# A change to a kernel

A Trainium2 kernel in raw Bass. Each change is traced through the code before it is run; then its result is given, and at the end why.

## The inputs

From the reference program:

~~~python
D_MODEL = 1024
BATCH = 1
SEQ = 256
DEPTH = 2
CHUNK = 64
N_A = DEPTH // 2
N_B = DEPTH - N_A
N_DENSE = (DEPTH + 1) // 2
N_MOE = DEPTH // 2
CONV_WIDTH = 31
HEAD_DIM = 64
N_HEADS = D_MODEL // HEAD_DIM
N_KV_HEADS = 4
GROUP = N_HEADS // N_KV_HEADS
WINDOW_CHUNKS = 2
NUM_BUCKETS = 32
MAX_DISTANCE = 128
D_FF = 2816
N_EXPERTS = 8
TOP_K = 2
D_FF_EXPERT = 3584
EPS = 1e-6
kernel_name = "yoco_conformer_swa_sink_moe"
_drawn_inputs = setup_inputs
def setup_inputs(seed: int = 0) -> dict:
    key = jax.random.key(seed)
    ks = jax.random.split(key, 32)
    f32 = jnp.float32
    def nrm(k, shape, fan_in):
        return jax.random.normal(k, shape, f32) * (fan_in ** -0.5)
    def gain(k, shape):
        return jnp.ones(shape, f32) + 0.01 * jax.random.normal(k, shape, f32)
    def small(k, shape, scale=0.01):
        return scale * jax.random.normal(k, shape, f32)
    D = D_MODEL
    return {
        "x": jax.random.normal(ks[0], (BATCH, SEQ, D), f32),
        "norm_mix_g": gain(ks[1], (DEPTH, D)),
        "norm_ffn_g": gain(ks[2], (DEPTH, D)),
        "conv_pw1_w": nrm(ks[3], (N_A, D, 2 * D), D),
        "conv_pw1_b": small(ks[4], (N_A, 2 * D)),
        "conv_dw_w": nrm(ks[5], (N_A, CONV_WIDTH, D), CONV_WIDTH),
        "conv_dw_b": small(ks[6], (N_A, D)),
        "conv_ln_g": gain(ks[7], (N_A, D)),
        "conv_ln_b": small(ks[8], (N_A, D)),
        "conv_pw2_w": nrm(ks[9], (N_A, D, D), D),
        "conv_pw2_b": small(ks[10], (N_A, D)),
        "kv_norm_g": gain(ks[11], (D,)),
        "w_k": nrm(ks[12], (D, N_KV_HEADS * HEAD_DIM), D),
        "w_v": nrm(ks[13], (D, N_KV_HEADS * HEAD_DIM), D),
        "w_q": nrm(ks[14], (N_B, D, N_HEADS * HEAD_DIM), D),
        "attn_sinks": small(ks[15], (N_B, N_HEADS), 0.5),
        "w_o": nrm(ks[16], (N_B, N_HEADS * HEAD_DIM, D), N_HEADS * HEAD_DIM),
        "rel_bias": small(ks[17], (NUM_BUCKETS, N_HEADS), 0.5),
        "ffd_w_gate": nrm(ks[18], (N_DENSE, D, D_FF), D),
        "ffd_w_up": nrm(ks[19], (N_DENSE, D, D_FF), D),
        "ffd_w_down": nrm(ks[20], (N_DENSE, D_FF, D), D_FF),
        "moe_router_w": nrm(ks[21], (N_MOE, D, N_EXPERTS), D),
        "moe_router_b": small(ks[22], (N_MOE, N_EXPERTS)),
        "moe_w_gate": nrm(ks[23], (N_MOE, N_EXPERTS, D, D_FF_EXPERT), D),
        "moe_w_up": nrm(ks[24], (N_MOE, N_EXPERTS, D, D_FF_EXPERT), D),
        "moe_w_down": nrm(ks[25], (N_MOE, N_EXPERTS, D_FF_EXPERT, D), D_FF_EXPERT),
        "final_norm_g": gain(ks[26], (D,)),
    }
def setup_inputs(seed=0):
    import zlib
    import numpy as np
    out = dict(_drawn_inputs(seed))
    spreads = {}
    factors = {'kv_norm_g': 8.0,
     'attn_sinks': 64.0,
     'final_norm_g': 31.468,
     'conv_ln_b': 2.895,
     'moe_router_b': 8.0}
    for name, (base, spread) in spreads.items():
        noise = np.random.default_rng([zlib.crc32(name.encode()), seed]).standard_normal(out[name].shape)
        drawn = base * np.exp(spread * noise) if base else spread * noise
        out[name] = __import__('jax').numpy.asarray(drawn.astype(out[name].dtype))
    for name, factor in factors.items():
        out[name] = (out[name] * factor).astype(out[name].dtype)
    return out
~~~

## The kernel

This version passes the check below. Parts that the changes do not touch are left out, as marked.

~~~python
import math
from contextlib import ExitStack
import numpy as np
import concourse.bass as bass
from concourse import mybir
P = 128
S = 256
D = 1024
TT = S // P
DC = D // P
HALF = 512
CONV = 31
# ... lines 13 to 42 left out
CV_MIX0, CV_MIX1, CV_FFN0, CV_FFN1, CV_KV, CV_PW1B, CV_DWB, CV_LNG, CV_LNB, CV_ROWS = (0, 8, 16, 24, 32, 40, 56, 64, 72,
# ... lines 44 to 51 left out
def spread(ap, dim, n):
    shape = list(ap.shape)
    shape[dim] = n
    return ap.broadcast_to(shape)
# ... lines 56 to 60 left out
def expert_units():
# ... lines 62 to 65 left out
    return [(kind, b, part) for kind, b in order for part in range(2)]
# ... lines 67 to 76 left out
def trunk(nc, x, norm_mix_g, norm_ffn_g, conv_pw1_w, conv_pw1_b, conv_dw_w, conv_dw_b, conv_ln_g,
# ... lines 78 to 81 left out
    with ctx:
        def sb(name, shape, dt=F32):
            return ctx.enter_context(nc.sbuf_tensor(name, shape, dt))
        def sem(name):
            return ctx.enter_context(nc.semaphore(name))
# ... lines 87 to 89 left out
        both = sb("both", [P, 2 * CHUNK + 2 * DC * S], F32R)
# ... lines 91 to 106 left out
        X = sb("X", [P, TT, D])
        R1 = sb("R1", [P, 2048])
        R2 = sb("R2", [P, DC * (S + CONV - 1)])
        R3 = sb("R3", [P, 3136])
        ident = sb("ident", [P, P])
        ones = sb("ones", [P, P])
        cv = sb("cv", [P, CV_ROWS])
# ... lines 114 to 131 left out
        PB = [ctx.enter_context(nc.psum_tensor(f"bank{b}", [P, HALF], F32)) for b in range(8)]
# ... lines 133 to 135 left out
        hT = R1[:, :].rearrange("p (k s) -> p k s", k=DC)
        hTb = both[:, CHUNK:CHUNK + 2 * DC * S].rearrange("p (k a s) -> p k a s", k=DC, a=2)
        hTh, hTl = hTb[:, :, 0, :], hTb[:, :, 1, :]
        upad = R2[:, :].rearrange("p (k s) -> p k s", k=DC)
        sq = R2[:, 0:2048].rearrange("p (k s) -> p k s", k=DC)
        dw = R3[:, 2816:3072].rearrange("p (k w) -> p k w", k=DC)
        rows = R3[:, 0:1024]
        pw2_bias = R3[:, 0:1024]
        cvrows = R3[0:CV_ROWS, 1024:1152]
        sig = R3[:, 1024:1536].rearrange("p (b s) -> p b s", b=2)
        vA = R3[:, 1536:1536 + DVE_CHUNKS * S].rearrange("p (k s) -> p k s", k=DVE_CHUNKS)
        vB = R1[:, 0:PE_CHUNKS * S].rearrange("p (k s) -> p k s", k=PE_CHUNKS)
        taps = prob[:, :, :, :, :].rearrange("p b t h k -> p (b t h) k")
        ln_std = R1[:, 1024:1280]
        ln_rstd = R1[:, 1280:1536]
        diag = R3[:, 2560:2816].rearrange("p (t c) -> p t c", t=TT)
        onehot = R3[0:BUCKETS, 1152:1152 + DELTAS]
        relb = R3[0:BUCKETS, 1344:1344 + HEADS]
        bias_rows = small[0:HEADS, 0:DELTAS]
        facth = ath[:, :, :].rearrange("p (c t) s -> p c (t s)", c=2)
        factl = atl[:, :, :].rearrange("p (c t) s -> p c (t s)", c=2)
        def fact_parts(i):
# ... lines 158 to 163 stand in the diff
        KTg = KT[:, CHUNK:].rearrange("p (j a s) -> p j a s", j=2, a=2)
        VB = R3[:, 1088:2112].rearrange("p (c d) -> p c d", c=4)
        probT = R1[:, :].rearrange("p (b t h q) -> p b t h q", b=2, t=TT, h=GROUP)
        softm = small[:, 0:192].rearrange("p (g v t h) -> p g v t h", g=KV_HEADS, v=6, t=TT)
        xgh = both[:, 2 * CHUNK + 2 * D:2 * CHUNK + 3 * D].rearrange("p (k s) -> p k s", k=DC)
# ... lines 169 to 172 left out
        act = R3[:, 0:512]
        iota = R3[:, 2816:3072]
        tri = R3[:, 2368:2496]
        iota_i = R3[:, 2112:2368].bitcast(I32)
# ... lines 177 to 207 left out
        stored = sem("stored")
        consts = sem("consts")
        cv_T = sem("cv_T")
        cv_ready = sem("cv_ready")
        squares = sem("squares")
# ... lines 213 to 219 stand in the diff
        glu_ready = sem("glu_ready")
        tap_act = sem("tap_act")
        tap_used = sem("tap_used")
        dwT = sem("dwT")
        v_ready = sem("v_ready")
# ... lines 225 to 232 left out
        x_upd = sem("x_upd")
# ... lines 234 to 236 left out
        fsum_ready = sem("fsum_ready")
# ... lines 238 to 293 left out
        h_high = sem("h_high")
        h_low = sem("h_low")
# ... lines 296 to 335 left out
        def tokens(ap, t):
            return ap[..., t * P:(t + 1) * P]
        def x_bank(t, half):
            return PB[2 * t + half]
        def xT_bank(k):
            return PB[4 + k // 2][:, (k % 2) * S:(k % 2 + 1) * S]
# ... lines 342 to 349 left out
        def _(sp):
# ... lines 351 to 357 left out
            for t in range(TT):
                sp.dma_start(X[:, t, :], x[0, t * P:(t + 1) * P, :]).then_inc(x_in[t], 16)
# ... lines 360 to 371 left out
            gate = ffd_w_gate[0].rearrange("(k p) f -> p k f", p=P)
            up = ffd_w_up[0].rearrange("(k p) f -> p k f", p=P)
            down = ffd_w_down[0].rearrange("(k p) f -> p k f", p=P)
            for n, (kind, i) in enumerate(dense_units()):
                if kind == "g":
                    load(U_FFD + n, gate[:, :, F_BLOCK * i:F_BLOCK * (i + 1)], 8)
                elif kind == "u":
# ... lines 379 to 392 left out
            def load_pass(i, e):
                for u, (kind, b, part) in enumerate(expert_units()):
# ... lines 395 to 414 left out
            sp.dma_start(gF, spread(final_norm_g.rearrange("(a d) -> a d", a=1), 0, P)).then_inc(gf_in, 16)
            for t in range(TT):
                for half in range(2):
                    cols = slice(half * HALF, (half + 1) * HALF)
                    sp.wait_ge(final_ready, 2 * t + half + 1)
                    sp.dma_start(out[0, t * P:(t + 1) * P, cols], X[:, t, cols]).then_inc(stored, 16)
            sp.wait_ge(stored, 16 * 2 * TT)
        @block.gpsimd
        def _(pool):
            pool.memset(ident[:, :], 0.0).then_inc(consts, 1)
            pool.memset(ones[:, :], 1.0 / D).then_inc(consts, 1)
            pool.memset(mhalf[:, :], -0.5).then_inc(consts, 1)
            pool.memset(eps[:, :], EPS).then_inc(consts, 1)
            pool.memset(upad[:, :, 0:CONV - 1], 0.0).then_inc(consts, 1)
            pool.wait_ge(consts, 5)
            pool.affine_select(out=ident[:, :], in_=ident[:, :], compare_op=ALU.not_equal, fill=1.0, base=0,
                               pattern=[[-1, P]], channel_multiplier=1).then_inc(consts, 1)
# ... lines 432 to 438 left out
            pool.dma_start(pw2_bias, spread(conv_pw2_b, 0, P)).then_inc(pw2b_in, 16)
            pool.dma_start(sinks[:, :], spread(attn_sinks, 0, P)).then_inc(late_in, 16)
            pool.dma_start(rb[:, :], spread(moe_router_b, 0, P)).then_inc(late_in, 16)
            pool.dma_start(rw[:, :, :], moe_router_w[0].rearrange("(k p) e -> p k e", p=P)).then_inc(router_in, 16)
            pool.dma_start(gB[:, :], spread(norm_ffn_g[1:2, :], 0, P)).then_inc(router_in, 16)
            pool.wait_ge(bias_row, 1)
            pool.dma_start(scratch, spread(small[0:HEADS, 0:DELTAS].rearrange("h (a d) -> h a d", a=1), 1, CHUNK))\
# ... lines 446 to 449 left out
            pool.memset(ones[:, :], 1.0).then_inc(consts, 1)
            for t in range(TT):
                root(2, t)
            pool.wait_ge(xT_done, 3 * 4)
            pool.iota(iota_i, pattern=[[1, S]], base=0, channel_multiplier=0).then_inc(consts, 1)
            pool.iota(slot_i[:, :], pattern=[[-P, 2]], base=0, channel_multiplier=1).then_inc(slot_count, 1)
            pool.memset(tri, 1.0).then_inc(consts, 1)
            pool.wait_ge(consts, 9)
            pool.affine_select(out=tri, in_=tri, compare_op=ALU.is_gt, fill=0.0, base=0,
                               pattern=[[1, P]], channel_multiplier=-1).then_inc(consts, 1)
# ... lines 460 to 475 left out
            for g in range(KV_HEADS):
                pool.wait_ge(rden_ready, g + 1)
                for t in range(TT):
                    pool.tensor_tensor(prob[:, g % 2, t], prob[:, g % 2, t],
                                       spread(softm[:, g, 5, t, :].rearrange("p (h a) -> p h a", a=1), 2, BAND),
                                       ALU.mult).then_inc(prob_ready, 1)
# ... lines 482 to 485 left out
            for t in range(TT):
                pool.wait_ge(x_upd, B_X + 2 * (t + 1))
                pool.tensor_tensor(hn[:, t, :], X[:, t, :], gB[:, :], ALU.mult).then_inc(hn_ready, 1)
                root(3, t)
            pool.wait_ge(gains_ready, 1)
            for t in range(TT):
                pool.tensor_scalar(first[:, t, :], first[:, t, :], g1[:, t:t + 1], None, ALU.mult)
                ins = pool.tensor_scalar(second[:, t, :], second[:, t, :], g2[:, t:t + 1], None, ALU.mult)
# ... lines 494 to 500 left out
            for t in range(TT):
                pool.tensor_scalar(hn[:, t, :], hn[:, t, :], rstd[:, 3, t:t + 1], None, ALU.mult).then_inc(hn_scaled, 1)
# ... lines 503 to 505 left out
            for t, part in enumerate((0, 1, 0)):
                pool.dma_start(sum_rows[t * P:(t + 1) * P, :], X[:, part, :]).then_inc(sums_begun, 16)
# ... lines 508 to 526 left out
            for t in range(TT):
                pool.dma_start(X[:, t, :], sum_rows[t * P:(t + 1) * P, :]).then_inc(x_back[t], 16)
# ... lines 529 to 531 left out
        def _(sa):
            vectors = [(CV_MIX0, norm_mix_g.rearrange("l (k p) -> (l k) p", p=P)),
                       (CV_FFN0, norm_ffn_g.rearrange("l (k p) -> (l k) p", p=P)),
# ... lines 535 to 541 left out
            def norm_square(n, t, junk):
                if n == 0:
                    sa.wait_ge(x_in[t], 16)
                else:
                    sa.wait_ge(x_upd, 4 * (n - 1) + 2 * (t + 1))
                sa.activation(junk[:, t * D:(t + 1) * D], X[:, t, :], ACT.Square,
                              accum_out=ss[:, n, t:t + 1]).then_inc(squares, 1)
            def norm_squares(n, junk):
                for t in range(TT):
                    norm_square(n, t, junk)
            def norm_out(n, dst, gain):
                for k in (0, 1, 4, 5):
                    sa.wait_ge(xT_done, 4 * n + k // 2 + 1)
                    sa.mul(dst[:, k, :], xT_bank(k), cv[:, gain + k:gain + k + 1]).then_inc(hT_act, 1)
            norm_squares(0, R1)
# ... lines 557 to 559 left out
            def make_taps(some):
                for m, (c, w) in some:
                    if m >= DIAGS:
                        sa.wait_ge(tap_used, m - DIAGS + 1)
                    sa.mul(taps[:, m % DIAGS, :], ident[:, :], dw[:, c, w:w + 1]).then_inc(tap_act, 1)
            for c in range(DC):
# ... lines 566 to 568 left out
                elif c == 4:
# ... lines 570 to 573 left out
                sa.activation(sig[:, c % 2, :], PB[2 + c // 2 % 2][:, (c % 2) * S:(c % 2 + 1) * S], ACT.Sigmoid,
                              bias=cv[:, CV_PW1B + DC + c:CV_PW1B + DC + c + 1]).then_inc(sig_ready, 1)
            def taps_to(c):
                return SHARED_TAPS + CONV * (c - DVE_CHUNKS)
            def conv_out(c):
                sa.wait_ge(tap_used, taps_to(c))
                sa.activation(v_chunk(c), PB[4 + c - DVE_CHUNKS][:, 0:S], ACT.Identity,
                              bias=cv[:, CV_DWB + c:CV_DWB + c + 1]).then_inc(v_act, 1)
# ... lines 582 to 589 left out
            for t in range(TT):
                for part, (lo, hi) in enumerate(((0, DVE_CHUNKS), (DVE_CHUNKS, DC))):
                    sa.wait_ge(vc_ready, 2 * t + part + 1)
                    sa.activation(tokens(sq[:, lo:hi, :], t), tokens(vA if part == 0 else vB, t),
# ... lines 594 to 599 left out
            for t in range(TT):
                for c in range(DC):
                    sa.wait_ge(vn_ready, 2 * t + (1 if c < DVE_CHUNKS else 2))
                    sa.activation(tokens(sq[:, c, :], t), tokens(v_chunk(c), t), ACT.Silu,
                                  bias=cv[:, CV_LNB + c:CV_LNB + c + 1],
                                  scale=cv[:, CV_LNG + c:CV_LNG + c + 1]).then_inc(s_ready, 1)
            def high_parts(n, later=0):
                for h in range(2):
                    if n >= U_MOE or half_no(n, h) >= SPLITS:
                        sa.wait_ge(halves_used, later * PASS_HALVES + (half_no(n, h) - SPLITS + 1))
                    if h == 0:
                        landed(sa, n, later)
                    sa.copy(wh[:, place(n, h), :], ring_half(n, h)).then_inc(wh_ready, 1)
            def norm_high(n, dst, gain):
# ... lines 614 to 619 stand in the diff
                sa.wait_ge(fact_ready, i + 1)
# ... lines 621 to 628 stand in the diff
                    sa.wait_ge(fact_ready, i - 1)
# ... lines 630 to 636 stand in the diff
                    sa.copy(frest[:, i % 2, 1, c, :], PB[6 + c][:, S:]).then_inc(frest_ready, 1)
                if 0 < i < FB - 1:
                    high_parts(dense_at["g", i + 1])
                fact_high(i)
                if i + 1 < FB:
                    high_parts(dense_at["u", i + 1])
            high_parts(dense_at["d", FB - 1])
            high_parts(U_KV)
            norm_squares(2, R1)
            norm_high(2, hTh, CV_KV)
# ... lines 647 to 653 stand in the diff
            for a in range(2):
                sa.copy(KTg[64 * a:64 * a + 64, :, 1, :],
                        PB[0][64:128, :].rearrange("p (j s) -> p j s", j=2)).then_inc(k_evicted, 1)
            sa.wait_ge(v_evicted, 3)
            sa.copy(VB[:, 1:4:2, :], PB[1][:, :].rearrange("p (c d) -> p c d", c=2)).then_inc(v_evicted, 1)
            high_parts(U_Q + 1)
            def queries(g):
                product_done(sa, U_Q + g)
                sa.mul(QT[:, 2 * g:2 * g + 2, :], q_bank(g)[:, :], HD ** -0.5).then_inc(q_ready, 1)
# ... lines 663 to 670 left out
            def probs_T(g):
                for t in range(TT):
                    sa.wait_ge(pT_done, TT * g + t + 1)
                    sa.copy(probT[:, g % 2, t], PB[own_bank(g) + t][:, :]).then_inc(pT_act, 1)
# ... lines 675 to 693 left out
            def router_in_T(t):
                sa.wait_ge(hrT_done, t + 1)
                sa.copy(tokens(hrT[:, 0:4, :], t), PB[4 + 2 * t][:, :].rearrange("p (k s) -> p k s", k=4))\
                    .then_inc(hrT_act, 1)
            def token_high(t):
                sa.wait_ge(hn_ready, t + 1)
                sa.wait_ge(rstd_ready, 3 * TT + t + 1)
                sa.mul(hnh[:, t, :], hn[:, t, :], rstd[:, 3, t:t + 1]).then_inc(hnh_ready, 1)
            norm_square(3, 0, R1)
            router_in_T(0)
            norm_square(3, 1, R1)
# ... lines 705 to 710 left out
            def take_rows():
                for half in range(2):
                    sa.wait_ge(rows_done, half + 1)
                    sa.copy(xg_rows[:, half * HALF:(half + 1) * HALF], PB[5 + half][:, :]).then_inc(rows_ready, 1)
            def take_xg(i):
                for q in range(2):
                    sa.wait_ge(gathered, 2 * i + q + 1)
                    sa.copy(xgh[:, 4 * q:4 * q + 4, :], PB[5 + q][:, :].rearrange("p (k s) -> p k s", k=4))\
                        .then_inc(xgh_ready, 1)
            def split_high(i, kind, b):
                for part in range(2):
                    high_parts(expert_at[kind, b, part], i)
# ... lines 723 to 725 left out
            def act_high(i, b):
                sa.wait_ge(actT_done, i * EB + (b + 1))
                sa.copy(ath[:, :, :], PB[2][:, :].rearrange("p (j s) -> p j s", j=4)).then_inc(ath_ready, 1)
            def expert_pass(i, last):
# ... lines 730 to 736 left out
                sa.copy(gate_now[:, :], slot_sums[:, 2:3]).then_inc(gate_moved, 1)
                if last:
                    sa.wait_ge(place_done, 1)
                    sa.copy(placeT[:, :], PB[7][:, 0:S]).then_inc(place_ready, 1)
# ... lines 741 to 754 left out
                for half in range(2):
                    cols = slice(half * HALF, (half + 1) * HALF)
                    if last:
                        sa.mul(yh[:, cols], PB[3 + half][:, :], gate_now[:, 0:1]).then_inc(y_high, 1)
                    else:
                        sa.mul(y_rows[:, cols], PB[3 + half][:, :], gate_now[:, 0:1]).then_inc(y_ready, 1)
# ... lines 761 to 772 left out
            for t in range(TT):
                sa.wait_ge(x_final, t + 1)
                sa.activation(R1[:, t * D:(t + 1) * D], X[:, t, :], ACT.Square,
                              accum_out=ss[:, 4, t:t + 1]).then_inc(squares, 1)
        @block.tensor
        def _(pe):
            used = [0]
            def consume(ins):
                used[0] += 1
                ins.then_inc(units_used, 1)
            def keep_busy(bank, n):
                for _ in range(n):
                    pe.matmul(PB[bank][:, 0:P], ident[:, :], ident[:, :], start=True, stop=True)
            pe.wait_ge(consts, 6)
# ... lines 787 to 792 stand in the diff
                    for k in range(DC):
                        mm = pe.matmul(xT_bank(k)[:, t * P:(t + 1) * P], X[:, t, k * P:(k + 1) * P], diag[:, t, :],
                                       start=True, stop=True)
                        if t == TT - 1 and k % 2:
                            mm.then_inc(xT_done, 1)
            def h_ready(n, k):
                pe.wait_ge(hT_dve if k // 2 % 2 else hT_act, 4 * n + k // 4 * 2 + k % 2 + 1)
            norm_T(0)
            pe.wait_ge(taps_in, 32)
            for c in range(DC):
                mm = pe.transpose(PB[3][:, 32 * c:32 * c + CONV], rows[32:32 + CONV, c * P:(c + 1) * P],
                                  ident[32:32 + CONV, 32:32 + CONV])
# ... lines 805 to 824 left out
            def add_to_mean(chunks):
                for c in chunks:
# ... lines 827 to 830 left out
                    mm = pe.matmul(PB[7][:, 0:S], ones[:, :], v_chunk(c), start=(c == 0), stop=(c == DC - 1))
# ... lines 832 to 844 left out
            keep_busy(1, 10)
            for t in range(TT):
                for c in range(DC):
                    pe.wait_ge(sq_ready, 2 * t + (1 if c < DVE_CHUNKS else 2))
                    mm = pe.matmul(PB[3 - t][:, 0:P], ones[:, :], tokens(sq[:, c, :], t), start=(c == 0),
                                   stop=(c == DC - 1))
                mm.then_inc(var_done, 1)
# ... lines 852 to 857 stand in the diff
                    w = slot(U_PW2 + k // 2).rearrange("p (k f) -> p k f", k=2)
                    for half in range(2):
                        mm = pe.matmul(x_bank(t, half)[:, :], tokens(sq[:, k, :], t),
                                       w[:, k % 2, half * HALF:(half + 1) * HALF], start=(k == 0),
                                       stop=(k == DC - 1))
                    if t == TT - 1 and k % 2:
# ... lines 864 to 870 stand in the diff
                return mm
            def parts(n, h, cols):
                return wh[:, place(n, h), cols], wl[:, place(n, h), cols]
            def column_product(n, banks, act_parts, ready):
                for h in range(2):
# ... lines 876 to 884 left out
            def row_product(n, banks, act_parts, first, last):
# ... lines 886 to 888 left out
                for h, t in order:
# ... lines 890 to 898 left out
                    elif last and h == 1:
                        mm.then_inc(tile_done, 1)
            def wide_product(n, banks, ready):
                for h in range(2):
                    split_done(pe, n, h)
                    for q in range(4):
                        k = 4 * h + q
                        ready(k)
                        for c in range(2):
                            wide, narrow = parts(n, h, slice(q * S + c * P, q * S + (c + 1) * P))
                            pe.matmul(banks[c][:, :], wide, hTb[:, k, :, :].rearrange("p a s -> p (a s)"),
# ... lines 910 to 925 stand in the diff
                if i == 0:
                    pe.wait_ge(x_upd, A_X)
                row_product(dense_at["d", i], x_bank, fact_parts(i), i == 0, i == FB - 1)
            dense_in(0)
            for i in range(1, FB):
                dense_in(i)
                dense_out(i - 1)
            dense_out(FB - 1)
# ... lines 934 to 940 stand in the diff
                    if t == 0 and k % 4 == 0:
                        split_done(pe, U_KV + 1, k // 4)
                    mm = three_passes(PB[1][:, t * S:(t + 1) * S], (tokens(hTh[:, k, :], t), tokens(hTl[:, k, :], t)),
                                      parts(U_KV + 1, k // 4, slice(k % 4 * S, (k % 4 + 1) * S)),
                                      k == 0, k == DC - 1)
            mm.then_inc(halves_used, 2)
            def query_product(g):
                if g >= 2:
                    pe.wait_ge(q_ready, g - 1)
                elif g == 1:
# ... lines 951 to 972 left out
            def values(g):
                for t in range(TT):
                    pe.wait_ge(prob_ready, TT * g + t + 1)
                    for r in range(GROUP):
                        mm = pe.transpose(PB[own_bank(g) + t][:, r * P:(r + 1) * P], prob[:, g % 2, t, r, :], ident[:, :])
# ... lines 978 to 989 left out
            def out_product(j):
# ... lines 991 to 994 left out
                row_product(U_O + j, x_bank, (hTh[:, 2 * j:2 * j + 2, :], hTl[:, 2 * j:2 * j + 2, :]), j == 0,
# ... lines 996 to 1012 left out
            for t in range(TT):
                pe.wait_ge(x_upd, B_X + 2 * (t + 1))
                for k in range(DC):
                    mm = pe.transpose(PB[4 + 2 * t + k // 4][:, k % 4 * P:(k % 4 + 1) * P], X[:, t, k * P:(k + 1) * P],
                                      ident[:, :])
                mm.then_inc(hrT_done, 1)
                if t == 0:
                    keep_busy(0, 3)
# ... lines 1021 to 1028 left out
            keep_busy(3, 11)
            pe.wait_ge(mask_ready, 1)
            pe.wait_ge(consts, 10)
            pe.matmul(PB[2][:, 0:E], tri, mask[:, 0, :], start=True, stop=True)
            pe.matmul(PB[2][:, E:2 * E], tri, mask[:, 1, :], start=True, stop=False)
            pe.matmul(PB[2][:, E:2 * E], ones[:, :], mask[:, 0, :], start=False, stop=True).then_inc(rank_done, 1)
            pe.matmul(PB[3][:, 0:E], ones[:, :], mask[:, 0, :], start=True, stop=False)
            pe.matmul(PB[3][:, 0:E], ones[:, :], mask[:, 1, :], start=False, stop=True).then_inc(counts_done, 1)
            keep_busy(7, 4)
# ... lines 1038 to 1053 left out
            def gather_T(i, begun):
                for q in range(2):
                    begun(q)
                    for k in range(4):
                        ch = (4 * q + k) * P
                        mm = pe.transpose(PB[5 + q][:, k * P:(k + 1) * P], xg_rows[:, ch:ch + P], ident[:, :])
                    mm.then_inc(gathered, 1)
            def expert_in(i, kind, b):
                bank = PB[0 if kind == "g" else 1]
                if b:
                    pe.wait_ge(sil_ready if kind == "g" else act_ready, i * EB + b)
                for part in range(2):
                    n = expert_at[kind, b, part]
                    if kind == "g" and b == 0:
# ... lines 1068 to 1100 left out
            def transpose_act(i, b):
                pe.wait_ge(act_ready, i * EB + (b + 1))
                for j in range(4):
                    mm = pe.transpose(PB[2][:, j * P:(j + 1) * P], act[:, j * P:(j + 1) * P], ident[:, :])
# ... lines 1105 to 1114 left out
            def expert_pass(i, last):
                if last:
                    for t in range(TT):
                        mm = pe.transpose(PB[7][:, t * P:(t + 1) * P], pick[:, t, :].bitcast(F32), ident[:, :])
# ... lines 1119 to 1155 left out
        def _(ve):
            chain = [0]
            def link(ins):
                chain[0] += 1
                ins.then_inc(dve, 1)
                ve.wait_ge(dve, chain[0])
            def mean_square(n, t):
                ve.wait_ge(squares, TT * n + t + 1)
                ve.tensor_scalar(ms[:, n, t:t + 1], ss[:, n, t:t + 1], 1.0 / D, EPS, ALU.mult, ALU.add)\
                    .then_inc(ms_ready, 1)
            def root_done(n, t):
                ve.wait_ge(rstd_ready, TT * n + t + 1)
            def scale_diag(n, t):
                root_done(n, t)
                ve.tensor_scalar(diag[:, t, :], ident[:, :], rstd[:, n, t:t + 1], None, ALU.mult)\
                    .then_inc(diag_ready, 1)
            def norm_out(n, dst, gain):
                for k in (2, 3, 6, 7):
                    ve.wait_ge(xT_done, 4 * n + k // 2 + 1)
                    ve.tensor_scalar(dst[:, k, :], xT_bank(k), cv[:, gain + k:gain + k + 1], None, ALU.mult)\
                        .then_inc(hT_dve, 1)
            def add_mix(n, t):
                if t == 0:
                    ve.wait_ge(tile_done, n)
                else:
                    product_done(ve, (U_FFD, U_KV, U_MOE)[n - 1] - 1)
                for half in range(2):
                    xs = X[:, t, half * HALF:(half + 1) * HALF]
                    ve.tensor_tensor(xs, x_bank(t, half)[:, :], xs, ALU.add).then_inc(x_upd, 1)
            mean_square(0, 0)
            mean_square(0, 1)
            ve.wait_ge(cv_T, 1)
            ve.tensor_copy(cv[:, :], PB[0][:, 0:CV_ROWS]).then_inc(cv_ready, 1)
            ve.wait_ge(consts, 6)
            scale_diag(0, 0)
            scale_diag(0, 1)
# ... lines 1192 to 1199 left out
            ve.wait_ge(xT_done, 4)
            for t in range(TT):
                ve.tensor_tensor(X[:, t, :], X[:, t, :], pw2_bias, ALU.add).then_inc(x_biased, 1)
            ve.wait_ge(cv_ready, 2)
            def glu(c):
                ve.wait_ge(sig_ready, c + 1)
                ve.scalar_tensor_tensor(out=upad[:, c, CONV - 1:], in0=PB[c // 2 % 2][:, (c % 2) * S:(c % 2 + 1) * S],
                                        scalar=cv[:, CV_PW1B + c:CV_PW1B + c + 1], in1=sig[:, c % 2, :],
                                        op0=ALU.add, op1=ALU.mult).then_inc(glu_ready, 1)
            def conv_tap(c, w):
                v = v_chunk(c)
                if w == 0:
                    ins = ve.tensor_scalar(v, upad[:, c, 0:S], dw[:, c, 0:1], cv[:, CV_DWB + c:CV_DWB + c + 1],
                                           ALU.mult, ALU.add)
                else:
                    ins = ve.scalar_tensor_tensor(out=v, in0=upad[:, c, w:w + S], scalar=dw[:, c, w:w + 1], in1=v,
                                                  op0=ALU.mult, op1=ALU.add)
# ... lines 1217 to 1222 left out
            for m, (c, w) in enumerate(vector_taps()):
# ... lines 1224 to 1227 left out
                elif c == DVE_CHUNKS and w == SHARED_TAPS:
# ... lines 1229 to 1239 left out
            for t in range(TT):
                mean = tokens(PB[7], t).rearrange("p (a s) -> p a s", a=1)
                ve.tensor_tensor(tokens(vA, t), tokens(vA, t), spread(mean, 1, DVE_CHUNKS), ALU.subtract)\
                    .then_inc(vc_ready, 1)
                ve.tensor_tensor(tokens(vB, t), tokens(vB, t), spread(mean, 1, PE_CHUNKS), ALU.subtract)\
                    .then_inc(vc_ready, 1)
            for t in range(TT):
                ve.wait_ge(std_ready, t + 1)
                link(ve.reciprocal(tokens(ln_rstd, t), tokens(ln_std, t)))
                r = tokens(ln_rstd, t).rearrange("p (a s) -> p a s", a=1)
                ve.wait_ge(vc_ready, 2 * t + 2)
                ve.tensor_tensor(tokens(vA, t), tokens(vA, t), spread(r, 1, DVE_CHUNKS), ALU.mult)\
                    .then_inc(vn_ready, 1)
                ve.tensor_tensor(tokens(vB, t), tokens(vB, t), spread(r, 1, PE_CHUNKS), ALU.mult)\
                    .then_inc(vn_ready, 1)
            def low_parts(n, later=0):
                for h in range(2):
                    ve.wait_ge(wh_ready, later * PASS_HALVES + (half_no(n, h) + 1))
                    ve.tensor_tensor(wl[:, place(n, h), :], ring_half(n, h), wh[:, place(n, h), :].bitcast(F32),
                                     ALU.subtract).then_inc(wl_ready, 1)
            norm_parts = [0]
            def norm_low(high_part, low_part, gain):
                for k in range(DC):
                    if k % 2 == 0:
                        norm_parts[0] += 2
                        ve.wait_ge(h_high, norm_parts[0])
                    ve.scalar_tensor_tensor(out=low_part[:, k, :], in0=xT_bank(k), scalar=cv[:, gain + k:gain + k + 1],
                                            in1=high_part[:, k, :].bitcast(F32), op0=ALU.mult,
                                            op1=ALU.subtract).then_inc(h_low, 1)
            ve.wait_ge(router_in, 32)
            ve.tensor_tensor(rw[:, :, :], rw[:, :, :],
                             spread(cv[:, CV_FFN1:CV_FFN1 + DC].rearrange("p (k a) -> p k a", a=1), 2, E),
                             ALU.mult).then_inc(rwg_ready, 1)
            ve.wait_ge(late_in, 32)
            ve.tensor_scalar(nsinks[:, :], sinks[:, :], -1.0, None, ALU.mult).then_inc(nsinks_ready, 1)
# ... lines 1275 to 1285 stand in the diff
                    ve.wait_ge(frest_ready, 4 * i + c + 1)
# ... lines 1287 to 1297 stand in the diff
                                 ALU.mult).then_inc(fact_ready, 1)
                if 0 < i < FB - 1:
                    low_parts(dense_at["g", i + 1])
                ve.wait_ge(facth_ready, i + 1)
                ve.tensor_tensor(fact_parts(i)[1], fact[:, i % 2], fact_parts(i)[0].bitcast(F32), ALU.subtract)\
                    .then_inc(factl_ready, 1)
# ... lines 1304 to 1307 left out
            for t in range(TT):
                add_mix(2, t)
                mean_square(2, t)
                scale_diag(2, t)
            norm_low(hTh, hTl, CV_KV)
            low_parts(U_KV + 1)
            for k in range(DC):
                if k % 2 == 0:
                    ve.wait_ge(q_high, k + 2)
                ve.scalar_tensor_tensor(out=ql[:, k, :], in0=xT_bank(k), scalar=cv[:, CV_MIX1 + k:CV_MIX1 + k + 1],
                                        in1=qh[:, k, :].bitcast(F32), op0=ALU.mult, op1=ALU.subtract)\
# ... lines 1319 to 1332 left out
            ve.wait_ge(consts, 8)
            ve.wait_ge(slot_count, 1)
            link(ve.tensor_copy(slot_no[:, :], slot_i[:, :]))
            link(ve.tensor_scalar(spare_row[:, :], slot_no[:, 0:1], float(S), None, ALU.add))
            link(ve.memset(token_cols[:, :, 1:2], 1.0))
            for t in range(TT):
                link(ve.tensor_scalar(token_cols[:, t, 0:1], slot_no[:, 0:1], float(t * P - S), None, ALU.add))
            link(ve.tensor_scalar(slot_no[:, 1:2], slot_no[:, 0:1], -1.0, None, ALU.mult))
            link(ve.tensor_copy(iota, iota_i))
            link(ve.memset(tabf, 0.0))
            link(ve.tensor_copy(tabf[:, 0:E], iota[:, 0:E]))
            link(ve.memset(tabf[:, 16 + E:16 + MAX_PASSES], float(P)))
            def softmax_front(g):
# ... lines 1346 to 1355 left out
                link(ve.tensor_reduce(softm[:, g, 0], prob[:, g % 2], AX.X, ALU.max))
                nsk = spread(nsinks[:, GROUP * g:GROUP * g + GROUP].rearrange("p (a h) -> p a h", a=1), 1, TT)
                sk = spread(sinks[:, GROUP * g:GROUP * g + GROUP].rearrange("p (a h) -> p a h", a=1), 1, TT)
                ve.scalar_tensor_tensor(out=softm[:, g, 1], in0=softm[:, g, 0], scalar=-1.0, in1=nsk, op0=ALU.mult,
# ... lines 1360 to 1362 left out
            def softmax_sum(g):
                ve.wait_ge(exp_done, g + 1)
                link(ve.tensor_tensor(softm[:, g, 3], softm[:, g, 3], softm[:, g, 4], ALU.add))
                ve.reciprocal(softm[:, g, 5], softm[:, g, 3]).then_inc(rden_ready, 1)
            def heads_out(g):
                ve.wait_ge(pv_done, g + 1)
                o = PB[own_bank(g)][:, :].rearrange("p (t j q) -> p t j q", t=TT, j=2)
                hi = hTh[:, 2 * g:2 * g + 2, :].rearrange("p j (t q) -> p t j q", t=TT)
                lo = hTl[:, 2 * g:2 * g + 2, :].rearrange("p j (t q) -> p t j q", t=TT)
                ve.tensor_copy(hi, o).then_inc(oh_ready, 1)
                ve.wait_ge(oh_ready, g + 1)
                ve.tensor_tensor(lo, o, hi.bitcast(F32), ALU.subtract).then_inc(o_ready, 1)
# ... lines 1375 to 1392 left out
            add_mix(3, 0)
            mean_square(3, 0)
            add_mix(3, 1)
            def router_in_T(t):
                ve.wait_ge(hrT_done, t + 1)
                ve.tensor_copy(tokens(hrT[:, 4:8, :], t), PB[5 + 2 * t][:, :].rearrange("p (k s) -> p k s", k=4))\
                    .then_inc(hrT_dve, 1)
            def token_low(t):
                ve.wait_ge(hnh_ready, t + 1)
                ve.scalar_tensor_tensor(out=hnl[:, t, :], in0=hn[:, t, :], scalar=rstd[:, 3, t:t + 1],
                                        in1=hnh[:, t, :].bitcast(F32), op0=ALU.mult,
                                        op1=ALU.subtract).then_inc(hnl_ready, 1)
            def choose(t):
                root_done(3, t)
                ve.wait_ge(logits_done, t + 1)
                link(ve.scalar_tensor_tensor(out=logit[:, t, :], in0=PB[t][:, 0:E], scalar=rstd[:, 3, t:t + 1],
                                             in1=rb[:, :], op0=ALU.mult, op1=ALU.add))
                link(ve.max(best[:, t, :], logit[:, t, :]))
                link(ve.max_index(best_i[:, t, :], best[:, t, :], logit[:, t, :]))
                link(ve.tensor_copy(bestf[:, t, :], best_i[:, t, :]))
                link(ve.tensor_scalar(first[:, t, :], iota[:, 0:E], bestf[:, t, 0:1], None, ALU.is_equal))
                link(ve.tensor_scalar(second[:, t, :], iota[:, 0:E], bestf[:, t, 1:2], None, ALU.is_equal))
            router_in_T(0)
            mean_square(3, 1)
# ... lines 1417 to 1421 left out
            ve.tensor_tensor(gap.rearrange("p (t a) -> p t a", a=1), best[:, :, 1:2], best[:, :, 0:1], ALU.subtract)\
# ... lines 1423 to 1426 left out
            link(ve.scalar_tensor_tensor(out=rankm, in0=PB[2][:, 0:2 * E].rearrange("p (t e) -> p t e", t=TT),
                                         scalar=1.0, in1=mask, op0=ALU.add, op1=ALU.mult))
            link(ve.tensor_scalar(rankm, rankm, -1.0, None, ALU.add))
# ... lines 1430 to 1433 left out
            link(ve.tensor_scalar(g2, gexp, 1.0, None, ALU.add))
            link(ve.reciprocal(g1, g2))
            ve.tensor_tensor(g2, gexp, g1, ALU.mult).then_inc(gains_ready, 1)
# ... lines 1437 to 1445 left out
            def take_rows(i):
# ... lines 1447 to 1449 left out
                ve.scalar_tensor_tensor(out=slot_sums[:, 3:4], in0=slot_sums[:, 1:2], scalar=slot_no[:, 1:2],
                                        in1=slot_sums[:, 0:1], op0=ALU.mult, op1=ALU.add).then_inc(row_step, 1)
                ve.wait_ge(row_step, 2 * i + 2)
                ve.tensor_tensor(row_next[:, :], slot_sums[:, 3:4], spare_row[:, :], ALU.add).then_inc(idx_ready, 1)
            def take_xg(i):
                for q in range(2):
                    ve.wait_ge(xgh_ready, 2 * i + q + 1)
                    ve.tensor_tensor(xgl[:, 4 * q:4 * q + 4, :], PB[5 + q][:, :].rearrange("p (k s) -> p k s", k=4),
                                     xgh[:, 4 * q:4 * q + 4, :].bitcast(F32), ALU.subtract).then_inc(xgl_ready, 1)
            def split_low(i, kind, b):
                for part in range(2):
                    low_parts(expert_at[kind, b, part], i)
            link(ve.tensor_scalar(over, PB[3][:, 0:E], float(P), None, ALU.is_gt))
            link(ve.tensor_tensor_scan(cum, ones[:, 0:E], over, 0.0, ALU.mult, ALU.add))
            link(ve.tensor_tensor(wide, over, iota[:, 0:E], ALU.mult))
            for j in range(MAX_PASSES - E):
                link(ve.scalar_tensor_tensor(out=best[:, 0, :], in0=cum, scalar=float(j + 1), in1=wide,
                                             op0=ALU.is_equal, op1=ALU.mult, accum_out=tabf[:, E + j:E + j + 1]))
            link(ve.tensor_scalar(tabf[:, 32:33], cum[:, E - 1:E], float(E), None, ALU.add))
            link(ve.tensor_scalar(tabf[:, 33:34], cum[:, E - 1:E], float(E - 1), None, ALU.add))
# ... lines 1470 to 1477 left out
            def act_low(i, b):
                ve.wait_ge(ath_ready, i * EB + (b + 1))
                ve.tensor_tensor(atl[:, :, :], PB[2][:, :].rearrange("p (j s) -> p j s", j=4),
                                 ath[:, :, :].bitcast(F32), ALU.subtract).then_inc(atl_ready, 1)
            def gate_up(i, b):
                ve.wait_ge(sil_ready, i * EB + (b + 1))
                product_done(ve, expert_at["u", b, 1], i)
                ve.tensor_tensor(act, PB[1][:, :], act, ALU.mult).then_inc(act_ready, 1)
# ... lines 1486 to 1491 left out
            def expert_pass(i, last):
# ... lines 1493 to 1518 left out
                else:
                    for half in range(2):
                        cols = slice(half * HALF, (half + 1) * HALF)
                        ve.wait_ge(y_high, half + 1)
                        ve.scalar_tensor_tensor(out=yl[:, cols], in0=PB[3 + half][:, :], scalar=gate_now[:, 0:1],
                                                in1=yh[:, cols].bitcast(F32), op0=ALU.mult,
                                                op1=ALU.subtract).then_inc(y_low, 1)
# ... lines 1526 to 1536 left out
            def final_scale(t, half):
                cols = slice(half * HALF, (half + 1) * HALF)
                root_done(4, t)
                ve.scalar_tensor_tensor(out=X[:, t, cols], in0=X[:, t, cols], scalar=rstd[:, 4, t:t + 1],
                                        in1=gF[:, cols], op0=ALU.mult, op1=ALU.mult).then_inc(final_ready, 1)
# ... lines 1542 to 1552 left out
    half, exact = BUCKETS // 2, BUCKETS // 4
# ... lines 1554 to 1575 left out
~~~

## The check

Each version is built for the chip and then run in the instruction-level simulator with its race detector on. The run must end, and the outputs must be finite and agree with the reference within bounds. A version can fail by a data race, a semaphore race, a deadlock, NaN or inf, wrong values, a read of memory that it has not written, or a refusal by the build. The simulator fills memory that was never written with NaN and refuses most reads of bytes that still belong to an earlier tile.

## Change 1, to the kernel above

~~~diff
--- before.py
+++ after.py
@@ -158,6 +158,7 @@
             return (qh[:, 0:2, :], ql[:, 0:2, :]) if i == FB - 1 else (facth, factl)
         fsil = R3[:, 0:1024].rearrange("p (b c) -> p b c", b=2)
         fact = R3[:, 1024:2048].rearrange("p (b j s) -> p b j s", b=2, j=2)
+        row1 = R3[:, 2048:2304].rearrange("p (a s) -> p a s", a=1)
         frest = R2[:, 0:2048].rearrange("p (b a c s) -> p b a c s", b=2, a=2, c=2)
         QT = R2[:, 0:2048].rearrange("p (k s) -> p k s", k=DC)
         KT = R3[:, 0:CHUNK + KV_HEADS * S]
@@ -213,7 +214,11 @@
         ms_ready = sem("ms_ready")
         rstd_ready = sem("rstd_ready")
         diag_ready = sem("diag_ready")
+        row_made = sem("row_made")
+        row_scale = sem("row_scale")
         xT_done = sem("xT_done")
+        xT_first = sem("xT_first")
+        frow_ready = sem("frow_ready")
         hT_act = sem("hT_act")
         hT_dve = sem("hT_dve")
         sig_ready = sem("sig_ready")
@@ -614,6 +619,12 @@
                 for k in range(DC):
                     sa.wait_ge(xT_done, 4 * n + k // 2 + 1)
                     sa.mul(dst[:, k, :], xT_bank(k), cv[:, gain + k:gain + k + 1]).then_inc(h_high, 1)
+            def norm_high_tile(t, done, base=0):
+                for k in range(DC):
+                    if k % 2 == 0:
+                        sa.wait_ge(done, base + k // 2 + 1)
+                    sa.mul(tokens(hTh[:, k, :], t), tokens(xT_bank(k), t), cv[:, CV_FFN0 + k:CV_FFN0 + k + 1])\
+                        .then_inc(h_high, 1)
             def fact_high(i):
                 if 0 < i < FB - 1:
                     product_done(sa, dense_at["d", i - 1])
@@ -621,8 +632,12 @@
                 sa.copy(fact_parts(i)[0], fact[:, i % 2]).then_inc(facth_ready, 1)
             high_parts(dense_at["g", 0])
             high_parts(dense_at["u", 0])
-            norm_squares(1, R1)
-            norm_high(1, hTh, CV_FFN0)
+            norm_square(1, 0, R1)
+            norm_high_tile(0, xT_first)
+            norm_high_tile(1, xT_done, 4)
+            norm_square(1, 1, R1)
+            sa.wait_ge(row_made, 1)
+            sa.copy(row1[:, 0, :], PB[0][:, 0:S]).then_inc(row_scale, 1)
             for i in range(FB):
                 product_done(sa, dense_at["g", i])
                 if i >= 2:
@@ -630,7 +645,7 @@
                 for c in range(2):
                     sa.copy(frest[:, i % 2, 0, c, :], PB[4 + c][:, S:]).then_inc(frest_ready, 1)
                 high_parts(dense_at["d", i - 1] if i else dense_at["g", 1])
-                sa.wait_ge(fsum_ready, i + 1)
+                sa.wait_ge(frow_ready, i + 1)
                 sa.activation(fsil[:, i % 2, :], fsil[:, i % 2, :], ACT.Silu).then_inc(fsil_ready, 1)
                 product_done(sa, dense_at["u", i])
                 for c in range(2):
@@ -647,7 +662,7 @@
             high_parts(U_KV + 1)
             for k in range(DC):
                 if k % 2 == 0:
-                    sa.wait_ge(h_low, DC + k + 2)
+                    sa.wait_ge(h_low, 2 * DC + k + 2)
                 sa.mul(qh[:, k, :], xT_bank(k), cv[:, CV_MIX1 + k:CV_MIX1 + k + 1]).then_inc(q_high, 1)
             high_parts(U_Q)
             product_done(sa, U_KV)
@@ -787,6 +802,19 @@
             keep_busy(1, 17)
             pe.wait_ge(params_in, 16 * 7)
             pe.transpose(PB[0][:, 0:CV_ROWS], cvrows, ident[0:CV_ROWS, 0:CV_ROWS]).then_inc(cv_T, 1)
+            def raw_T(n, t, done):
+                for half in range(2):
+                    pe.wait_ge(x_upd, 4 * (n - 1) + 2 * t + half + 1)
+                    for k in range(4 * half, 4 * half + 4):
+                        mm = pe.transpose(xT_bank(k)[:, t * P:(t + 1) * P], X[:, t, k * P:(k + 1) * P], ident[:, :])
+                        if done is not None and k % 2:
+                            mm.then_inc(done, 1)
+            def scale_row(n):
+                pe.wait_ge(diag_ready, TT * n + TT)
+                pe.wait_ge(consts, 7)
+                for t in range(TT):
+                    mm = pe.matmul(PB[0 if n == 1 else 2][:, t * P:(t + 1) * P], ones[:, :], diag[:, t, :], start=True, stop=True)
+                mm.then_inc(row_made, 1)
             def norm_T(n):
                 for t in range(TT):
                     pe.wait_ge(diag_ready, TT * n + t + 1)
@@ -852,6 +880,8 @@
             keep_busy(1, 10)
             for t in range(TT):
                 for k in range(DC):
+                    if t == 1 and k == 4:
+                        raw_T(1, 0, xT_first)
                     if t == 0 and k % 2 == 0:
                         landed(pe, U_PW2 + k // 2)
                     pe.wait_ge(s_ready, DC * t + k + 1)
@@ -864,7 +894,9 @@
                         consume(mm)
                 if t == 0:
                     mm.then_inc(tile_done, 1)
-            keep_busy(7, 10)
+            keep_busy(0, 2)
+            pe.wait_ge(h_low, DC)
+            raw_T(1, 1, xT_done)
             def three_passes(out_bank, a, b, start, stop, **kw):
                 for n, (lhs, rhs) in enumerate(((a[0], b[0]), (a[1], b[0]), (a[0], b[1]))):
                     mm = pe.matmul(out_bank, lhs, rhs, start=start and n == 0, stop=stop and n == 2, **kw)
@@ -910,16 +942,15 @@
                                       start=(k == 0), stop=False)
                             mm = pe.matmul(banks[c][:, 0:S], narrow, hTh[:, k, :], start=False, stop=(k == DC - 1))
                     mm.then_inc(halves_used, 1)
-            norm_T(1)
             def dense_in(i):
                 for kind, bank, free in (("g", 4, fsum_ready), ("u", 6, fact_ready)):
                     if i:
                         pe.wait_ge(free, i)
-                    elif kind == "g":
-                        pe.wait_ge(h_low, 4)
+                    elif kind == "u":
+                        scale_row(1)
                     def ready(k):
                         if i == 0 and kind == "g":
-                            pe.wait_ge(h_low, k + 1)
+                            pe.wait_ge(h_low, DC + k + 1)
                     wide_product(dense_at[kind, i], (PB[bank], PB[bank + 1]), ready)
             def dense_out(i):
                 pe.wait_ge(factl_ready, i + 1)
@@ -934,7 +965,7 @@
             norm_T(2)
             pe.wait_ge(x_upd, B_X)
             def kv_input(k):
-                pe.wait_ge(h_low, DC + k + 1)
+                pe.wait_ge(h_low, 2 * DC + k + 1)
             column_product(U_KV, lambda j: PB[0][:, j * S:(j + 1) * S], (hTh, hTl), kv_input)
             for t in range(TT):
                 for k in range(DC):
@@ -1275,11 +1306,23 @@
             low_parts(dense_at["g", 0])
             low_parts(dense_at["u", 0])
             ve.wait_ge(x_biased, 2)
-            for t in range(TT):
-                add_mix(1, t)
-                mean_square(1, t)
-                scale_diag(1, t)
-            norm_low(hTh, hTl, CV_FFN0)
+            def norm_low_tile(t):
+                for k in range(DC):
+                    if k % 2 == 0:
+                        norm_parts[0] += 2
+                        ve.wait_ge(h_high, norm_parts[0])
+                    ve.scalar_tensor_tensor(out=tokens(hTl[:, k, :], t), in0=tokens(xT_bank(k), t),
+                                            scalar=cv[:, CV_FFN0 + k:CV_FFN0 + k + 1],
+                                            in1=tokens(hTh[:, k, :], t).bitcast(F32), op0=ALU.mult,
+                                            op1=ALU.subtract).then_inc(h_low, 1)
+            add_mix(1, 0)
+            mean_square(1, 0)
+            scale_diag(1, 0)
+            norm_low_tile(0)
+            add_mix(1, 1)
+            norm_low_tile(1)
+            mean_square(1, 1)
+            scale_diag(1, 1)
             for i in range(FB):
                 product_done(ve, dense_at["g", i])
                 for c in range(2):
@@ -1287,11 +1330,17 @@
                     ins = ve.tensor_tensor(fsil[:, i % 2, c * S:(c + 1) * S], PB[4 + c][:, 0:S], frest[:, i % 2, 0, c, :],
                                            ALU.add)
                 ins.then_inc(fsum_ready, 1)
+                if i == 0:
+                    ve.wait_ge(row_scale, 1)
+                ve.wait_ge(fsum_ready, i + 1)
+                gate = fsil[:, i % 2, :].rearrange("p (c s) -> p c s", c=2)
+                ve.tensor_tensor(gate, gate, spread(row1, 1, 2), ALU.mult).then_inc(frow_ready, 1)
                 low_parts(dense_at["d", i - 1] if i else dense_at["g", 1])
                 product_done(ve, dense_at["u", i])
                 for c in range(2):
                     ve.wait_ge(frest_ready, 4 * i + 2 + c + 1)
                     link(ve.tensor_tensor(fact[:, i % 2, c, :], PB[6 + c][:, 0:S], frest[:, i % 2, 1, c, :], ALU.add))
+                link(ve.tensor_tensor(fact[:, i % 2], fact[:, i % 2], spread(row1, 1, 2), ALU.mult))
                 ve.wait_ge(fsil_ready, i + 1)
                 ve.tensor_tensor(fact[:, i % 2].rearrange("p j s -> p (j s)"),
                                  fact[:, i % 2].rearrange("p j s -> p (j s)"), fsil[:, i % 2, :],
~~~

### Trace

1. Hunks, in order.
 - `row1 = R3[:, 2048:2304]`: new 256-column view.
 - New semaphores `row_made`, `row_scale`, `xT_first`, `frow_ready`.
 - ACT gains `norm_high_tile`; it writes `hTh` per token tile from `xT_bank`.
 - ACT's order becomes square 0, high tile 0, high tile 1, square 1, then a copy PB[0] to `row1`.
 - ACT's Silu waits `frow_ready`; the query input waits `h_low` 2*DC+k+2.
 - PE gains `raw_T` (PB[4..7], `x_upd`) and `scale_row` (PB[0], `diag`, `ones`).
 - `raw_T(1, 0)` enters the pw2 product at t=1, k=4; `keep_busy(0, 2)`, a `h_low` wait and `raw_T(1, 1)` follow the product.
 - `norm_T(1)` goes. `dense_in` loses `pe.wait_ge(h_low, 4)`, gains `scale_row(1)`, and `ready` waits DC+k+1. `kv_input` shifts by DC.
 - DVE gains `norm_low_tile`, a new order, and two multiplies by `row1`.

2. Arithmetic. Is the norm still right without rstd in `hTh`? `scale_row` computes `ones.T @ diag`, which puts rstd of token q in column q on every partition, if `ones` holds 1.0. Pool's five memsets and the `affine_select` make `consts` 6, and `pool.memset(ones[:, :], 1.0)` makes 7; `pe.wait_ge(consts, 7)` therefore sees 1.0. Gate is scaled before Silu and up before the product, so the values agree.

3. `raw_T(1, 0)`. It waits `x_upd` 1 for k=0..3 and 2 for k=4..7, matching the two halves of `add_mix(1, 0)`. It needs DVE to pass `low_parts` of g0 and u0 first. PE has consumed pw2 units 0 and 1 by then (k=1 and k=3 at t=1). Whether g0 and u0 can land then depends on ring lines that are left out; no verdict rests on that. PB[4..7] had earlier readers on ACT and DVE (`conv_out`, the mean subtraction); those precede `vc_ready` and `vn_ready`, which ACT waited on before the `s_ready` that PE waits on.

4. Tile 0 consumers. `xT_first` rises at k=1,3,5,7, so after count 1 PB[4] is filled and PE moves to PB[5]. ACT reads k=0,1 only after that. DVE waits `h_high` 2, 4, 6, 8, so ACT has finished both chunks of a bank before DVE reads it. No two engines meet in a bank.

5. `keep_busy(0, 2)` writes PB[0], which is `x_bank(0, 0)`. Is DVE still reading it? `raw_T(1, 0)` already waited `x_upd` 2, after both reads of that tile; closed.

6. `raw_T(1, 1)` overwrites the tile 1 columns of PB[4..7] after `pe.wait_ge(h_low, DC)`, i.e. after all eight tile 0 reads by DVE, which follow ACT's. It waits `x_upd` 3 and 4. `xT_done` was 4 after `norm_T(0)`; it now goes to 5..8, and `norm_high_tile(1, xT_done, 4)` waits 5..8. Matching.

7. Counts on DVE. `norm_parts` reaches 8 after tile 0, 16 after tile 1, then 18 to 24 for the KV norm; ACT supplies 8, 16, 24. `h_low` is 8, 16, then 17..24, matching 2*DC+k+1 in `kv_input`.

8. The removed wait in `dense_in(0)`. Formerly, for g, `pe.wait_ge(h_low, 4)` stood before the first matmul: chunks 0..3 of `xT_bank`, which occupy PB[4] and PB[5], had been read before PE wrote those banks. What replaces it? For i=0 and g neither branch now waits: `if i` is false and `elif kind == "u"` is false. `wide_product` calls `split_done(pe, n, 0)`, then `ready(0)`, which waits `h_low` 8+0+1 = 9, then issues, for c=0, `pe.matmul(banks[0][:, :], ...)` over all 512 columns of PB[4], and for c=1 over all of PB[5].

9. At `h_low` = 9 only tile 1, chunk 0 has been read by DVE. Still to be read are chunk 1 of tile 1, `xT_bank(1)` = PB[4][:, 256:512], columns 384:512 of the bank, and chunks 2 and 3 in PB[5]. DVE's next instruction is `norm_low_tile(1)` at k=1, with `in0=tokens(xT_bank(k), t)`. ACT's chunks 2 and 3 may also be unread, since `h_high` 10 is all that DVE's k=0 needed.

10. Could `split_done` close this? Its body is not printed. By its use it concerns the weight halves, and those parts are written by `low_parts(dense_at["g", 0])`, which DVE issues before `add_mix(1, 0)`, long before tile 1. A wait on that work cannot cover a later read. `raw_T(1, 1)` waits only on `h_low` 8 and `x_upd`. Nothing else is called between it and `dense_in(0)`; the intervening lines are function definitions. So no edge orders DVE's k=1, 2, 3 reads before the matmuls at k=0. The old threshold would correspond to 12 here. The Trainium skill's PSUM page states that a TensorE write and a VectorE or ScalarE read in one bank and quadrant collide, and that hardware does not arbitrate.

11. The up product: by then `ready(7)` has waited 16, so PB[6] and PB[7] are free. `scale_row(1)` waits `diag_ready` 4, reached by `scale_diag(1, 1)`; ACT has issued square 1 before its `row_made` wait, so no cycle appears. PB[0] is next written by `dense_out(0)` after `factl_ready`, which follows DVE's `row_scale` wait and hence ACT's copy.

12. `row1` bytes 2048:2304 of R3. `fact` ends at 2048. `iota_i` starts at 2112, but Pool writes it after `xT_done` 12, which needs `norm_T(2)`, after the dense loop. ACT writes `row1` after its own Silu reads of `vA`. `spread(row1, 1, 2)` gives [128, 2, 256], the shape of `gate` and of `fact[:, i % 2]`; all SBUF operands. `frow_ready` counts i+1 for the Silu. These hold.

13. Weighing. The one fault is the missing release of PB[4] and PB[5]: the first gate matmuls may overwrite transposed x while DVE, and possibly ACT, still reads it. It is unordered on every schedule, and the race detector would meet it before any output is compared. Forecast: a PSUM data race between PE's first gate matmuls and the tile 1 normalisation reads.

Verdict before the run: it fails with a data race (chance of passing: 4 in 100).

### Result

The version failed with a data race.

~~~text
PsumBankConflict: PSUM bank conflict (core 0): PE WRITE(bank4) and the earlier DVE READ(bank4) both use PSUM bank 4, partitions 0-31, and nothing orders them: the earlier instruction is DVE instruction #227 and engine PE is only synchronized with DVE instructions through #226.
Prior Instruction I-7115 : DVE TensorScalarPtr out=[dt.float32r@both_set+960:[[4224, 128], [1, 128]]] in=[dt.float32@bank4_set+384:[[512, 128], [1, 128]], dt.float32@cv_set+17:[[80, 128], [1, 1]], dt.float32@both_set+704:[[4224, 128], [1, 128]]] op0=AluOpType.mult reverse0=False op1=AluOpType.subtract reverse1=False apply_transpose=False is_tensor_scalar_addr=False is_scalar_tensor_tensor=True is_tensor_tensor_scan=False negate_second_output=False  update:S[h_low]++1
Current Instruction I-3167 :  PE Matmult wait:S[h_low]>=9 out=[dt.float32@bank4_set:[[512, 128], [1, 512]]] in=[dt.float32r@both_set+64:[[4224, 128], [1, 512]], dt.float32r@wh_set:[[4096, 128], [1, 128]]] start_tensor_calc=True stop_tensor_calc=False tile_size=(128, 128) tile_position=(0, 0) 
~~~

## Trying a fix

Steps 8 to 10 found this. PE's matmul after `h_low` >= 9 overwrites `bank4` while DVE #227 reads `bank4` from column 384; PE is synchronized only through #226. A wait for `DC + 4` before the first gate matmul must release PB[4] and PB[5].

~~~diff
--- before.py
+++ after.py
@@ -947,5 +947,7 @@
                     if i:
                         pe.wait_ge(free, i)
-                    elif kind == "u":
+                    elif kind == "g":
+                        pe.wait_ge(h_low, DC + 4)
+                    else:
                         scale_row(1)
                     def ready(k):
~~~

At `h_low` 12 DVE has read chunks 0 to 3 of tile 1, and its `h_high` waits cover ACT's reads, so PB[4] and PB[5] are free. No cycle appears, since those reads need only `raw_T(1, 1)`. PB[6] and PB[7] stay covered by `ready(7)`. The remaining risk is a fault beyond this point, in `row1`, the PB[0] copy or left-out lines; the printed counts agree, so a pass is expected. Chance of passing: 86 in 100.

The patched version passed the check.

The patched version passed in the simulator and was not run on a chip. The patch cures the fault and keeps the change. For the k=0 matmuls with c=0 it waits longer than PB[4] requires: `DC + 2` frees that bank and `DC + 4` frees PB[5], so the overlap of those matmuls with the reads of chunks 2 and 3 is given up. The forecast's "need only `raw_T(1, 1)`" is false: the DVE reads also wait for ACT's `h_high` counts and follow `add_mix(1, 1)`.

## Why change 1 failed

The first gate matmuls write all 512 columns of PB[4] and PB[5] on all partitions, so the first write into each bank must wait for the last read of the chunks in that bank; the wait of `ready(0)` for `h_low` 9 does not give this. Before the change, `pe.wait_ge(h_low, 4)` did. The Trainium skill's PSUM page says that a TensorE write and a VectorE read in one bank and quadrant at once are not arbitrated, raise an error and mostly return wrong data.

The trace in hindsight. The forecast of a failure was right. Steps 8 to 10 decided it, and step 10 also gave the needed count.

The phrase in step 13, "unordered on every schedule", holds for the DVE pair in the message. By the printed code it holds also for ACT's reads of chunks 2 and 3 in PB[5], since `h_low` 9 needs only `h_high` 10 (step 9); the message does not name ACT. Step 12 calls columns of R3 "bytes", and it leaves out `VB`, whose columns 1088 to 2111 also overlap `row1`.

Step 3 left a question about left-out ring lines open and said so; step 10 inferred `split_done` from its use. The message settles the doubt about `split_done`, since PE was not synchronized with the read it names. The pass of the patched version shows that the rest of the change, `row1` and `scale_row` included, meets the check in the simulator.

To carry over. When a whole-tile normalisation is split by token tiles and a bank-release wait goes with the old code, recompute the count at which every chunk sharing each PSUM bank has been read; a per-chunk input wait releases a bank only if its count covers the last read of every chunk there, as `ready(7)` does for PB[6] and PB[7] and `ready(0)` does not for PB[4] and PB[5].
